# A change to a kernel

A Trainium2 kernel in Tile. Each change is traced through the code before it is run; then its result is given, and at the end why.

## The reference

~~~python
import math
import jax, jax.numpy as jnp
from jax import lax
import numpy as np
D_MODEL = 1024
BATCH = 1
SEQ = 1024
DEPTH = 2
N_A = DEPTH // 2
N_B = DEPTH - N_A
EXPAND = 2
A_WIDTH = EXPAND * D_MODEL
POOL_WINDOWS = (2, 4, 8, 16)
N_POOL_GROUPS = len(POOL_WINDOWS)
GROUP_WIDTH = A_WIDTH // N_POOL_GROUPS
HEAD_DIM = 64
N_HEADS = D_MODEL // HEAD_DIM
N_KV_HEADS = max(1, N_HEADS // 8)
GQA_GROUPS = N_HEADS // N_KV_HEADS
B_WIDTH = N_HEADS * HEAD_DIM
WINDOW = 128
BLOCK = 128
N_BUCKETS = 32
MAX_DISTANCE = 128
EPS = 1e-6
NEG_INF = -1e30
kernel_name = "yoco_pool_swa_sink_hybrid"
def rmsnorm(x, g):
    xf = x.astype(jnp.float32)
    y = xf * lax.rsqrt(jnp.mean(xf * xf, axis=-1, keepdims=True) + EPS)
    return y.astype(x.dtype) * g
def modulate(h, shift, scale):
    return h * (1 + scale[:, None, :]) + shift[:, None, :]
def t5_causal_buckets():
    i = np.arange(BLOCK)[:, None]
    j = np.arange(2 * BLOCK)[None, :]
    n = np.maximum(i + BLOCK - j, 0)
    max_exact = N_BUCKETS // 2
    large = max_exact + (np.log(np.maximum(n, 1) / max_exact) / math.log(MAX_DISTANCE / max_exact)
                         * (N_BUCKETS - max_exact)).astype(np.int32)
    large = np.minimum(large, N_BUCKETS - 1)
    return np.where(n < max_exact, n, large).astype(np.int32)
def band_mask(n_blocks):
    i = jnp.arange(BLOCK)[:, None]
    j = jnp.arange(2 * BLOCK)[None, :]
    rel = i + BLOCK - j
    band = (rel >= 0) & (rel < WINDOW)
    blk = jnp.arange(n_blocks)[:, None, None]
    return band[None] & ((blk > 0) | (j[None] >= BLOCK))
def causal_multiscale_pool(u):
    S = u.shape[1]
    uf = u.astype(jnp.float32)
    csp = jnp.pad(jnp.cumsum(uf, axis=1), ((0, 0), (1, 0), (0, 0)))
    t = jnp.arange(S)
    outs = []
    for g, w in enumerate(POOL_WINDOWS):
        c_g = csp[..., g * GROUP_WIDTH:(g + 1) * GROUP_WIDTH]
        upper = c_g[:, 1:]
        lower = jnp.pad(c_g, ((0, 0), (w, 0), (0, 0)))[:, 1:S + 1]
        count = jnp.minimum(t + 1, w).astype(jnp.float32)[None, :, None]
        outs.append((upper - lower) / count)
    return (jnp.concatenate(outs, axis=-1) - uf).astype(u.dtype)
def pool_mixer(h, w_in, w_group, scale, w_out):
    B, S, _ = h.shape
    u, z = jnp.split(h @ w_in, 2, axis=-1)
    p = causal_multiscale_pool(u).reshape(B, S, N_POOL_GROUPS, GROUP_WIDTH)
    y = jnp.einsum('bsgc,gcd->bsgd', p, w_group).reshape(B, S, A_WIDTH) * scale
    return (y * jax.nn.silu(z)) @ w_out
def shared_kv_blocks(x, c_act, kv_norm_g, kv_ada_w, kv_ada_b, w_kv):
    B, S, _ = x.shape
    nb = S // BLOCK
    shift, scale = jnp.split(c_act @ kv_ada_w + kv_ada_b, 2, axis=-1)
    hk = modulate(rmsnorm(x, kv_norm_g), shift, scale)
    kv = (hk @ w_kv).reshape(B, S, 2, N_KV_HEADS, HEAD_DIM)
    k, v = kv[:, :, 0], kv[:, :, 1]
    def to_band(t):
        prev = jnp.pad(t, ((0, 0), (BLOCK, 0), (0, 0), (0, 0)))[:, :S]
        prev = prev.reshape(B, nb, BLOCK, N_KV_HEADS, HEAD_DIM)
        cur = t.reshape(B, nb, BLOCK, N_KV_HEADS, HEAD_DIM)
        return jnp.concatenate([prev, cur], axis=2).transpose(1, 0, 2, 3, 4)
    return to_band(k), to_band(v)
def swa_sink_mixer(h, kb, vb, pos_bias, mask, w_in, sinks, w_out):
    B, S, _ = h.shape
    nb = S // BLOCK
    q, z = jnp.split(h @ w_in, 2, axis=-1)
    q = q * (HEAD_DIM ** -0.5)
    qb = q.reshape(B, nb, BLOCK, N_KV_HEADS, GQA_GROUPS, HEAD_DIM).transpose(1, 0, 2, 3, 4, 5)
    sink = sinks.astype(jnp.float32).reshape(N_KV_HEADS, GQA_GROUPS)[None, :, :, None, None]
    def block_fn(args):
        qn, kn, vn, mn = args
        s = jnp.einsum('bqhgd,bkhd->bhgqk', qn, kn).astype(jnp.float32) + pos_bias
        s = jnp.where(mn[None, None, None], s, NEG_INF)
        m = jnp.maximum(jnp.max(s, axis=-1, keepdims=True), sink)
        p = jnp.exp(s - m)
        p = p / (jnp.sum(p, axis=-1, keepdims=True) + jnp.exp(sink - m))
        return jnp.einsum('bhgqk,bkhd->bqhgd', p.astype(vn.dtype), vn)
    o = lax.map(block_fn, (qb, kb, vb, mask))
    o = o.transpose(1, 0, 2, 3, 4, 5).reshape(B, S, B_WIDTH)
    return (o * jax.nn.silu(z)) @ w_out
def setup_inputs(seed: int = 0) -> dict:
    key = jax.random.key(seed)
    ks = jax.random.split(key, 18)
    D, E, GW = D_MODEL, A_WIDTH, GROUP_WIDTH
    nrm = jax.random.normal
    f32 = jnp.float32
    return {
        "x": nrm(ks[0], (BATCH, SEQ, D), f32),
        "c": nrm(ks[1], (BATCH, D), f32),
        "norm_g": 1.0 + 0.05 * nrm(ks[2], (DEPTH, D), f32),
        "ada_w": 0.5 * D ** -0.5 * nrm(ks[3], (DEPTH, D, 3 * D), f32),
        "ada_b": 0.02 * nrm(ks[4], (DEPTH, 3 * D), f32),
        "a_w_in": D ** -0.5 * nrm(ks[5], (N_A, D, 2 * E), f32),
        "a_w_group": GW ** -0.5 * nrm(ks[6], (N_A, N_POOL_GROUPS, GW, GW), f32),
        "a_scale": 1.0 + 0.1 * nrm(ks[7], (N_A, E), f32),
        "a_w_out": E ** -0.5 * nrm(ks[8], (N_A, E, D), f32),
        "kv_norm_g": 1.0 + 0.05 * nrm(ks[9], (D,), f32),
        "kv_ada_w": 0.5 * D ** -0.5 * nrm(ks[10], (D, 2 * D), f32),
        "kv_ada_b": 0.02 * nrm(ks[11], (2 * D,), f32),
        "w_kv": D ** -0.5 * nrm(ks[12], (D, 2 * N_KV_HEADS * HEAD_DIM), f32),
        "b_w_in": D ** -0.5 * nrm(ks[13], (N_B, D, 2 * B_WIDTH), f32),
        "b_sinks": 0.5 * nrm(ks[14], (N_B, N_HEADS), f32),
        "b_w_out": B_WIDTH ** -0.5 * nrm(ks[15], (N_B, B_WIDTH, D), f32),
        "rel_bias": 0.5 * nrm(ks[16], (N_BUCKETS, N_HEADS), f32),
        "final_g": 1.0 + 0.05 * nrm(ks[17], (D,), f32),
    }
def reference(x, c, norm_g, ada_w, ada_b, a_w_in, a_w_group, a_scale, a_w_out,
              kv_norm_g, kv_ada_w, kv_ada_b, w_kv, b_w_in, b_sinks, b_w_out,
              rel_bias, final_g):
    S = x.shape[1]
    nb = S // BLOCK
    c_act = jax.nn.silu(c)
    buckets = t5_causal_buckets()
    pos_bias = rel_bias[buckets].astype(jnp.float32).transpose(2, 0, 1)
    pos_bias = pos_bias.reshape(N_KV_HEADS, GQA_GROUPS, BLOCK, 2 * BLOCK)[None]
    mask = band_mask(nb)
    kb = vb = None
    for l in range(DEPTH):
        shift, scale, gate = jnp.split(c_act @ ada_w[l] + ada_b[l], 3, axis=-1)
        if l < N_A:
            h = modulate(rmsnorm(x, norm_g[l]), shift, scale)
            y = pool_mixer(h, a_w_in[l], a_w_group[l], a_scale[l], a_w_out[l])
        else:
            if l == N_A:
                kb, vb = shared_kv_blocks(x, c_act, kv_norm_g, kv_ada_w, kv_ada_b, w_kv)
            j = l - N_A
            h = modulate(rmsnorm(x, norm_g[l]), shift, scale)
            y = swa_sink_mixer(h, kb, vb, pos_bias, mask, b_w_in[j], b_sinks[j], b_w_out[j])
        x = x + gate[:, None, :] * y
    return rmsnorm(x, final_g)
_drawn_inputs = setup_inputs
def setup_inputs(seed=0):
    import zlib
    import numpy as np
    out = dict(_drawn_inputs(seed))
    spreads = {}
    factors = {'norm_g': 3.9,
     'ada_b': 3.756,
     'a_scale': 2.896,
     'kv_norm_g': 8.0,
     'kv_ada_b': 8.0,
     'b_sinks': 64.0,
     'rel_bias': 3.267}
    for name, (base, spread) in spreads.items():
        noise = np.random.default_rng([zlib.crc32(name.encode()), seed]).standard_normal(out[name].shape)
        drawn = base * np.exp(spread * noise) if base else spread * noise
        out[name] = __import__('jax').numpy.asarray(drawn.astype(out[name].dtype))
    for name, factor in factors.items():
        out[name] = (out[name] * factor).astype(out[name].dtype)
    return out
~~~

## The kernel

This version passes the check below. Parts that the changes do not touch are left out, as marked.

~~~python
from contextlib import ExitStack
import sys
import numpy as np
from einops import rearrange as _rearrange
import concourse.bacc as _bacc
import concourse.bass as bass
import concourse.tile as _tile
from concourse import mybir
from concourse.bass_utils import run_bass_kernel_spmd as _run
from concourse.masks import make_identity
from concourse._compat import with_exitstack
F32 = mybir.dt.float32
# ... lines 13 to 16 left out
P = 128
D = 1024
T = 1024
H = 512
KT = D // P
WINDOWS = (2, 4, 8, 16)
EPS = 1e-6
NEG = -1e30
PAD = 16
C_ADAB, C_NG, C_KVB, C_KVG, C_ASC, C_FG, C_SINK = 0, 48, 64, 80, 88, 104, 112
NPACK = 128
LAGS = (6.2, 8.0)
GAPS = (6.9, 6.9, 6.6, 6.6, 6.6, 6.6, 6.6, 6.6)
FIRST = 3.2
PREP = (2.6, 4.0, 2.5)
# ... lines 32 to 41 stand in the diff
def lies(t):
    return t.rearrange("p (b c) -> p b c", b=2)
def apart(t):
    return t.rearrange("p (c b) -> p b c", b=2)
def moving(t):
    return t.rearrange("p (b c) -> p c b", b=2)
def lies_by_block(t):
    return t.rearrange("p (a b c) -> p a b c", b=2, c=P // 2)
def apart_by_block(t):
# ... lines 51 to 62 left out
PE, ACT, DVE, POOL, SP = ENGINES.values()
LAG = {PE: 0.25, ACT: 0.15, DVE: 0.12, POOL: 0.12, SP: 0.0}
class Tile:
    def __init__(self, home, steps, on):
        self.home, self.steps, self.on = home, steps, on
    def cut(self, on, name, *args, **kw):
        return Tile(self.home, (*self.steps, (name, args, kw)), on)
    def __getitem__(self, i):
        first, *rest = i if isinstance(i, tuple) else (i,)
        if self.on.shape[0] == 4 and first != slice(None):
            a, b, _ = first.indices(P)
            first = slice(a // 32, -(-b // 32))
        return self.cut(self.on[(first, *rest)], "__getitem__", i)
    def rearrange(self, how, **kw):
        return self.cut(_rearrange(self.on, how, **kw), "rearrange", how, **kw)
    def bitcast(self, dtype):
        return self.cut(self.on, "bitcast", dtype)
    def unsqueeze(self, i):
        return self.cut(np.expand_dims(self.on, i), "unsqueeze", i)
# ... lines 82 to 85 left out
        for name, args, kw in self.steps:
# ... lines 87 to 95 left out
        self.on = np.arange(rows * int(np.prod(shape[1:]))).reshape(rows, *shape[1:])
        self.ring = pool.rings.setdefault(kw["tag"], []) if "tag" in kw else None
        self.bufs = kw.get("bufs", pool.bufs)
# ... lines 99 to 127 left out
        self.work, self.pool, self.bufs, self.rings = work, pool, bufs, {}
    def tile(self, shape, dtype, **kw):
        home = Home(self, shape, dtype, kw)
        if not self.work.noting:
            home.place()
            home.real()
        return Tile(home, (), home.on)
# ... lines 135 to 144 left out
        self.at, self.engine, self.length, self.kb, self.f = at, engine, length, kb, f
        self.due, self.lag = due, LAG[engine]
        self.needs, self.next, self.held, self.done, self.ready = set(), [], False, None, 0.0
class Work:
# ... lines 149 to 159 left out
    def add(self, engine, name, frame, f, args, kw):
        self.count += 1
        line, file = frame.f_lineno, frame.f_code.co_filename
        outs = [kw["out"] if "out" in kw else args[0], kw.get("accum_out")]
        tiles = [a for a in (*args, *kw.values()) if isinstance(a, Tile)]
# ... lines 165 to 173 left out
        n.tiles = tiles
# ... lines 175 to 184 left out
def cost(engine, name, out, tiles, op):
    n = out.columns() if isinstance(out, Tile) else 0
    more = "scalar_tensor" in name or len(tiles) > 2 and engine == ACT
# ... lines 188 to 203 left out
def in_list(notes, begin):
# ... lines 205 to 230 left out
    def sooner(n, now):
        late = max(0.0, free[PE] - queue[-1].want) if queue else 0.0
# ... lines 233 to 247 left out
    for _ in notes:
# ... lines 249 to 264 left out
        (queue.pop() if n.engine == PE else waiting[n.engine].remove(n))
# ... lines 266 to 272 left out
        for m in n.next:
            left[m] -= 1
            m.ready = max(m.ready, n.done + (n.lag if m.engine != n.engine else 0.0))
            if not left[m] and m.engine != PE:
                waiting[m.engine].append(m)
    return sorted(notes, key=lambda n: (n.begin, n.at))
@with_exitstack
def trunk(ctx, tc, xT, x_again, c, pack, ada_first, ada_rest, wu0_in, wg0_in, wa, wg, wao, wkv,
# ... lines 281 to 283 left out
    def pool(name, bufs, on=ctx, **kw):
        return Pool(nc, on.enter_context(tc.tile_pool(name=name, bufs=bufs, **kw)), bufs)
# ... lines 286 to 288 left out
    hp = pool("hpool", 8)
    sp = pool("small", 2)
# ... lines 291 to 293 left out
    def bank(tag):
        return pp.tile([P, H], F32, tag=tag, name="ps_" + tag, bufs=BANKS[tag])
# ... lines 296 to 300 left out
    def half(q):
        return slice(q * H, (q + 1) * H)
    pk = cp.tile([P, NPACK], F32, name="pk")
    xt, xk = [], []
    def new_x():
        xt[:] = [xp.tile([P, 2, T], F32, tag="x", name="x", bufs=4) for _ in range(KT // 2)]
        xk[:] = [xt[k // 2][:, k % 2, :] for k in range(KT)]
# ... lines 308 to 332 left out
    def split_w(raw):
        wh = wp.tile([P, 1024], F32R, tag="wh", name="wh")
        nc.scalar.copy(out=wh, in_=raw)
        wl = wp.tile([P, 1024], F32R, tag="wl", name="wl")
        nc.vector.tensor_sub(out=wl, in0=raw, in1=wh.bitcast(F32))
        return wh, wl
    def fetch(*srcs):
        r = []
        for src in srcs:
            r.append(wp.tile([P, 1024], F32, tag="raw", name="raw"))
            nc.sync.dma_start(r[-1], src)
        return r
    def load_w(src):
        return split_w(*fetch(src))
    kept_w, turns = {}, [0]
    def keep(key, hi, lo, queue=nc.sync):
        kept_w[key] = [kp.tile([P, 1024], F32, name="kw") for _ in range(2)]
        for dst, src in zip(kept_w[key], (hi, lo)):
            queue.dma_start(dst, src.bitcast(F32))
# ... lines 352 to 355 left out
    def rstd_stats(sq, n, more=None):
# ... lines 357 to 377 left out
            sqh[q] = sp.tile([P, H], F32, tag="xn", name="sqh", bufs=5)
            nc.scalar.activation(sqh[q], xs, AF.Square)
        else:
            sq_t[n, q] = sp.tile([P, H], F32, tag="xn", name="sq", bufs=5)
            nc.scalar.activation(sq_t[n, q], xs, AF.Square)
    def square_a(n, q, add=None):
        if n:
            (add or nc.vector).tensor_add(out=sqh[q], in0=sqh[q], in1=sq_t.pop((n, q)))
    def square_add(n, q, add=None):
        square_s(n, q)
        square_a(n, q, add)
    def dense_mm(ps, w, off, acts, k, n):
        lh, ll = w[0][:, off + k * P:off + (k + 1) * P], w[1][:, off + k * P:off + (k + 1) * P]
        mm(ps, lh, acts(k, 0), start=k == 0, stop=False)
        mm(ps, lh, acts(k, 1), start=False, stop=False)
        mm(ps, ll, acts(k, 0), start=False, stop=k == n - 1)
    def passes(ps, w, off, acts, n, start=True, stop=True):
        ks = list(range(n)) if isinstance(n, int) else n
        for k in ks:
            lh = w[0][:, off + k * P:off + (k + 1) * P]
            ll = w[1][:, off + k * P:off + (k + 1) * P]
            for s, (lhs, hl) in enumerate(((lh, 0), (lh, 1), (ll, 0))):
                for q, p in ps:
                    mm(p, lhs, acts(k, hl, q), start=start and k == ks[0] and s == 0,
                       stop=stop and k == ks[-1] and s == 2)
    with ExitStack() as sa:
        ap = pool("apool", 1, sa)
        def tmp(n=PAD + T):
            return ap.tile([P, 2 * PAD + T], F32, tag="tmp", name="tmp", bufs=3)[:, :n]
        def unit(name, dtype=F32R, shape=(P, 2, 2, H)):
            return ap.tile(list(shape), dtype, tag="h", name=name, bufs=6)
        slots_at = []
        def slot(name):
            if not slots_at:
                slots_at.append(ap.tile([P, SLOT_FILL], F32, name="fill2"))
            return ap.tile([P, 2, H], F32R, tag="wo", name=name, bufs=4)
        dp = pool("dram", 1, sa, space=bass.MemoryType.DRAM)
        first_t = unit("first", F32, (P, 2, T))
        cact = ap.tile([P, T], F32, name="cact")
        raw0 = wp.tile([P, 1024], F32, tag="raw", name="raw")
        def ada_dot(raw, ca, col, bcol):
            nc.vector.tensor_tensor_reduce(
                out=raw, in0=raw, in1=ca, scale=0.5, scalar=pk[:, bcol:bcol + 1],
                op0=ALU.mult, op1=ALU.add, accum_out=adac[:, col:col + 1])
        rest_cols = ([(16 + i, C_ADAB + 16 + i) for i in range(8)]
                     + [(48 + i, C_KVB + i) for i in range(16)]
                     + [(24 + i, C_ADAB + 24 + i) for i in range(24)])
        rest_at = [0]
        def ada_step():
            if rest_at[0] < len(rest_cols):
                i = rest_at[0]
                raw = tmp()[:, :T]
                nc.sync.dma_start(raw, ada_rest[i])
                ada_dot(raw, cact, *rest_cols[i])
                rest_at[0] += 1
# ... lines 433 to 439 left out
        second_t = ap.tile([P, 2, T], F32, tag="szu", name="second", bufs=1)
# ... lines 441 to 444 left out
        raws, ads = {}, {}
        def fetch_c(ci):
            nc.sync.dma_start(wgr[:, ci, :], wg0_in[ci])
            if ci:
                raws[ci] = (wp.tile([P, 1024], F32, tag="raw", name="raw") if ci == 1
# ... lines 450 to 461 left out
        def split_wg(ci):
            raw, hi, lo = wgr[:, ci, :], *[t[:, ci, :] for t in wgs]
            nc.scalar.copy(out=hi, in_=raw)
            nc.vector.tensor_sub(out=lo, in0=raw, in1=hi.bitcast(F32))
        def split_wu(ci, cols=slice(0, T), high=nc.scalar.copy):
            if len(wus) <= ci:
                wus.append(hp.tile([P, 2, T], F32R, tag="h", name="wu"))
# ... lines 469 to 472 left out
        def join_mm(m, ps, ci, passes=(0, 1, 2)):
# ... lines 474 to 493 left out
        def block(k, q):
            c, i = k // 4, k % 4
            if (q, c) == (1, 0):
                if (k, q) not in blk_k:
                    t = slot("a21")
                    blk_k[k, q] = t[:, 0, :], t[:, 1, :]
            elif (k, q) not in blk_k:
                if (q, c, i // 2) not in blk:
                    blk[q, c, i // 2] = hp.tile([P, 2, 2, H], F32R, tag="h", name="ha")
                t = blk[q, c, i // 2]
                blk_k[k, q] = t[:, i % 2, 0, :], t[:, i % 2, 1, :]
            return blk_k[k, q]
# ... lines 506 to 509 left out
        def first_h(k, q):
            a, b, h, _ = first_parts(k, q)
# ... lines 512 to 514 left out
        def first_l(k, q):
            _, b, h, l = first_parts(k, q)
# ... lines 517 to 519 left out
        def first_mm(k, q, passes=(0, 1, 2)):
# ... lines 521 to 523 left out
            order = [(s, i) for s in passes for i in range(4)]
            if (k, q) == (KT - 1, 1):
                order.sort(key=lambda e: e[1])
            for s, i in order:
                w, hl = ((0, 0), (1, 0), (0, 1))[s]
# ... lines 529 to 580 left out
        nc.scalar.activation(ctanh, cact, AF.Tanh, scale=0.5)
# ... lines 582 to 625 left out
        nc.scalar.copy(out=rbs[0], in_=bc)
# ... lines 627 to 639 left out
        nc.scalar.copy(out=rbs[1], in_=bc)
# ... lines 641 to 646 left out
        late = [0]
# ... lines 648 to 667 left out
        def next_bank():
            i = ring[0]
            ring[0] += 1
            return bank(("d", "tp", "d", "o", "d", "S", "d", "S")[i % 8])
# ... lines 672 to 702 left out
        def pool_split(g, ct, u):
            cur = pooled(g, u)
            p = pts[ct] = xp.tile([P, 2, T], F32R, tag="x", name="p", bufs=4)
            hi, lo = p[:, 0, :], p[:, 1, :]
# ... lines 707 to 709 left out
        def sum_part(i, j, hl):
            return sums_t[i][j // 2][:, j % 2, hl, :]
        def block_sums(j):
            if j % 2 == 0:
                for i in range(4):
                    sums_t[i].append(hp.tile([P, 2, 2, H], F32R, tag="h", name="hs") if i == 0
# ... lines 716 to 720 left out
            add, sub = ALU.add, ALU.subtract
            parts = ((0, f22, f21, bs, f22, add, add), (2, f21, f11, None, f21, None, sub),
                     (1, f11, f22, b1, f11, sub, sub), (3, f12, f12, b2, f11, add, sub))
            for i, s, a, shift, b, op0, op1 in parts:
# ... lines 725 to 729 left out
                nc.scalar.copy(out=sum_part(i, j, 0), in_=s)
            for i, s, *_ in parts:
                nc.vector.tensor_sub(out=sum_part(i, j, 1), in0=s,
                                     in1=sum_part(i, j, 0).bitcast(F32))
        def weight_parts(raws):
            ws = [None] * 7
            def new(i):
                t = (wp.tile([P, 2, H], F32R, tag=("wh", "wl")[i in (1, 5)], name="ws")
                     if i in (0, 1, 4, 5) else slot("ws"))
                ws[i] = t
            for i in (0, 1, 2, 6, 3, 4, 5):
                new(i)
            full = lambda: sp.tile([P, H], F32, tag="xn", name="tw", bufs=5)
            b11, b21 = raws[0][:, half(0)], raws[0][:, half(1)]
            b12, b22 = raws[1][:, half(0)], raws[1][:, half(1)]
            def split(i, src):
                nc.scalar.copy(out=ws[i][:, 0, :], in_=src)
                nc.vector.tensor_sub(out=ws[i][:, 1, :], in0=src, in1=ws[i][:, 0, :].bitcast(F32))
# ... lines 748 to 752 left out
            yield ws
# ... lines 754 to 756 left out
            yield ws
# ... lines 758 to 760 left out
            yield ws
            split(4, diff(b22, b12))
            split(5, b22)
            split(6, t4)
            yield ws
        def weight_blocks(raws):
            return list(weight_parts(raws))[-1]
        def product(ps, w, acts, start):
            for k in range(4):
                lh, ll = w[:, 0, k * P:(k + 1) * P], w[:, 1, k * P:(k + 1) * P]
# ... lines 771 to 779 stand in the diff
                return ps
            a, e = next_bank(), next_bank()
            product(a, ws[0], b_acts(0, 0), True)
            b = seed(a)
            product(e, ws[1], s_acts(0), True)
            p5 = sp.tile([P, H], F32, tag="xn", name="p5", bufs=5)
            nc.scalar.copy(out=p5, in_=e)
            product(a, ws[2], s_acts(1), False)
            c = seed(a)
            product(b, ws[3], b_acts(0, 1), False)
            evac(0, 0, b, None)
            product(a, ws[4], s_acts(2), False)
            d = seed(a)
            evac(1, 1, a, p5)
            product(c, ws[5], s_acts(3), False)
            evac(1, 0, c, p5)
            product(d, ws[6], b_acts(1, 1), False)
            evac(0, 1, d, None)
        def take_u(u, q, ps, more):
            dst = u[:, PAD + q * H:PAD + (q + 1) * H]
            if more is None:
                nc.scalar.copy(out=dst, in_=ps)
            else:
                nc.vector.tensor_add(out=dst, in0=ps, in1=more)
        def take_z(sz, q, ps, more):
            if more is not None:
                nc.vector.tensor_add(out=ps, in0=ps, in1=more)
            to, ps = lies(sz[:, half(q)]), apart(ps)
            nc.scalar.activation(to, ps, AF.Tanh, scale=0.5)
            nc.vector.scalar_tensor_tensor(out=to, in0=to, scalar=1.0, in1=ps,
                                           op0=ALU.add, op1=ALU.mult)
        def residual(n, q, ps, col):
            xs = xk[n][:, half(q)]
            if q == 0:
# ... lines 814 to 820 stand in the diff
            gf = tmp()[:, :T] if ys[1] is None else ys[1]
            for q in range(2):
                nc.vector.scalar_tensor_tensor(
# ... lines 824 to 832 stand in the diff
        def take_first(i):
            u = first_u[i] = tmp(2 * PAD + T)
            for q in range(2):
                cs = slice(q * H // 2, (q + 1) * H // 2)
                nc.scalar.copy(out=lies(u)[:, :, cs], in_=apart(psu[i, q]))
            nc.scalar.copy(out=u[:, PAD + H - 1:PAD + H], in_=psu[i, 0][:, 0:1])
        def pool_first(i):
            u, p = first_u.pop(i), tmp()[:, :T]
            to = p.rearrange("p (q b c) -> p q b c", q=2, b=2)
            parts = lambda a: u[:, a:a + H].rearrange("p (q c) -> p q c", q=2)
            even, odd, ahead = [parts(a) for a in (0, PAD + H, PAD + H - 1)]
            nc.vector.tensor_sub(out=to[:, :, 0, :], in0=ahead, in1=even)
            nc.vector.tensor_sub(out=to[:, :, 1, :], in0=even, in1=odd)
            nc.sync.dma_start(kept_y[i], p)
        gate_tiles = [None]
        def gate_first(d):
            y = tmp()[:, :T]
            nc.sync.dma_start(y, kept_y[d])
            gated(d, ([y[:, half(q)] for q in range(2)], y), gate_tiles[0][:, d % 2, :])
        def z_first(d, ps):
            for q in range(2):
                take_z(gate_tiles[0][:, d, :], q, ps[q], None)
# ... lines 855 to 860 stand in the diff
        for g in range(1, 4):
# ... lines 862 to 867 stand in the diff
        pool_first(0)
        take_first(1)
        pool_first(1)
        ps0 = gemm_full(w, 0, z_acts, KT)
        w = load_w(wa[17])
        block_sums(1)
        block_sums(2)
        take_first(2)
        pool_first(2)
        take_first(3)
        ps1 = gemm_full(w, 0, z_acts, KT)
        made = weight_parts(fetch(wa[18], wa[19]))
        next(made)
        block_sums(3)
        next(made)
        gate_tiles[0] = sz_tile()
        z_first(0, ps0)
        pool_first(3)
        next(made)
        z_first(1, ps1)
        w_first = next(made)
# ... lines 889 to 922 stand in the diff
            if kind == "U":
                parts = []
                pair_products(w, lambda *args: parts.append(args))
                for t in (1, 0):
                    u = shifted()
                    for tt, q, ps, more in parts:
                        if tt == t:
                            take_u(u, q, ps, more)
                    pool_split(g, 2 * j + t, u)
            elif kind == "Z":
                gate_tiles[0] = sz = sz_tile()
# ... lines 934 to 1033 stand in the diff
                self.xn = {}
            def fold_h(self, k, f):
                if k % 2 == 0:
                    self.tiles.append(hp.tile([P, 2, 2, H], F32R, tag="h", name="hm"))
                a, b, h = self.args(k)
                self.xn[k] = f
                nc.vector.scalar_tensor_tensor(out=f, in0=xk[k][:, half(self.q)], scalar=a,
                                               in1=self.rb, op0=ALU.mult, op1=ALU.mult)
                nc.scalar.activation(h, f, AF.Identity, bias=b, scale=1.0)
            def fold_l(self, k):
                _, b, h = self.args(k)
                nc.vector.scalar_tensor_tensor(
                    out=self.tiles[k // 2][:, k % 2, 1, :], in0=self.xn.pop(k),
                    scalar=b, in1=h.bitcast(F32), op0=ALU.add, op1=ALU.subtract)
            def args(self, k):
                a, b = self.a0 + k, self.shift + k
                return acol[:, a:a + 1], adac[:, b:b + 1], self.tiles[k // 2][:, k % 2, 0, :]
            def __call__(self, k, i, q=0):
                return moving(self.tiles[k // 2][:, k % 2, i, :])
        rb = slot("rb")[:, 0, :].bitcast(F32)
        hk0 = Modulated(0, rb, 8, 48)
        h10 = Modulated(0, rb, 16, 24)
        got = {}
        plan = []
        def at(t, f, *args, due=12.0):
            plan.append((t, len(plan), f, args, due))
        def put(k, f, *args):
            got[k] = f(*args)
        def step_h(m, k):
            if k % 2 == 0:
                got["xn"] = tmp()
            m.fold_h(k, got["xn"][:, half(k % 2)])
# ... lines 1066 to 1094 stand in the diff
        def late_load(i):
            got["late", i] = tmp()[:, :T]
            nc.sync.dma_start(got["late", i], ada_rest[rest_at[0] + i])
        def late_dot(i):
            ada_dot(got.pop(("late", i)), cact, *rest_cols[rest_at[0] + i])
        row = kp.tile([KT, P], F32, name="row")
        n_late = len(rest_cols) - rest_at[0]
        for i in range(n_late):
            at(-0.6, late_load, i)
            at(4.2 + 1.35 * i, late_dot, i)
        at(9.0, lambda: nc.scalar.dma_start(row.rearrange("n p -> p n"), adac[:, 40:48]))
        at(NT - 0.01, lambda: put("st", rstd_stats, sqh[0], 4))
        at(2 * NT - 0.01, lambda: nc.scalar.copy(out=rb, in_=rstd_spread(got["st"], 4)))
        for i in range(16):
            m = (hk0, h10)[i // 8]
            t = 2 * NT + STEP[0] + STEP[1] * i
            at(t, step_h, m, i % 8, due=0.65 * (i % 8) - 0.5)
            at(t + STEP[2], m.fold_l, i % 8, due=0.65 * (i % 8) - 0.3)
        for j, w in enumerate(("wk", "wv")):
            for k in range(KT):
                def kv_mm(j, k, w):
                    if k == 0:
                        got["ps" + w] = bank("d")
                    dense_mm(got["ps" + w], got[w], 0, hk0, k, KT)
                at(NT * nl + NT * 2 * j + NT / 4 * k, kv_mm, j, k, w)
        for _, _, f, args, nc.due in sorted(plan, key=lambda e: e[:2]):
            f(*args)
# ... lines 1122 to 1129 left out
    class Buf:
        def __init__(self, make, ring=None, turns=0):
            self.make, self.tile, self.touched, self.parts = make, None, [], {}
            self.old = self.before = None
            if ring is not None:
# ... lines 1135 to 1164 left out
        for buf, _ in (*reads, *writes):
            touched.setdefault(buf, buf.touched)
            buf.touched.append(n)
        for buf, part in reads:
# ... lines 1169 to 1171 left out
        for buf, part in writes:
# ... lines 1173 to 1177 left out
    def in_order():
# ... lines 1179 to 1205 left out
        for _ in notes:
            best = None
            for e, some in waiting.items():
                if e == PE:
                    some = queue[-1:] if queue and not left[queue[-1]] else []
                if some:
                    begin = max(free[e], min(n.ready for n in some))
                    n = min((n for n in some if n.ready <= begin),
                            key=lambda n: (n.want, number[n]))
# ... lines 1215 to 1218 left out
            (queue.pop() if n.engine == PE else waiting[n.engine].remove(n))
            free[n.engine] = begin + n.length
            for m in n.next:
# ... lines 1222 to 1227 left out
                if not left[m] and m.engine != PE:
                    waiting[m.engine].append(m)
        return sorted(notes, key=lambda n: (n.begin, number[n]))
# ... lines 1231 to 1236 left out
    X = [there(x) for x in xk]
# ... lines 1238 to 1244 left out
    def dense_step(ps, w, off, acts, k, n, cols):
        ks = slice(off + k * P, off + (k + 1) * P)
# ... lines 1247 to 1255 left out
        ps = bank_of("d")
# ... lines 1257 to 1260 left out
    def keys(q, hk, ps=None):
# ... lines 1262 to 1282 left out
    def values(q, hk, ps=None):
# ... lines 1284 to 1345 left out
    def two_rows(b, kv):
        t = twos[b, kv] = tile_of("vd", bp, [P, 2, 2, 64], F32R, 4)
        def part(x, to):
            of, blk = slice(64 * x, 64 * x + 64), b - x
            note(SP, 0.35, lambda: nc.sync.dma_start(
                t()[to:to + 64, x].bitcast(F32), VS[of, 2 * blk + kv].bitcast(F32)),
                [(VSb, (blk // 4, 0)), (VSb, (blk // 4, 1))], [(t, (x, to))], 2.2)
# ... lines 1353 to 1355 left out
    def attend(q, r, b):
# ... lines 1357 to 1362 left out
        pt = tile_of("P", bp, [P, 4, P + 8], F32, 2)
# ... lines 1364 to 1367 left out
        ks = slice((b - 1) * P if b else 0, (b + 1) * P)
        k_on = [(t, (h, x)) for t in (KHb[kv], KLb[kv]) for h in range(2)
                for x in sorted({max(b - 1, 0) // 4, b // 4})]
        def scores(j):
            bk = bank_of("S")
            s = lambda: bk().rearrange("p (e c) -> p e c", e=2)
            lo = 0 if b else P
# ... lines 1375 to 1412 left out
        def turn():
            to = tp().rearrange("p (h i c) -> p i h c", h=2, i=4)
# ... lines 1415 to 1479 left out
        of = tile_of("of", bp, [P, 2 * P], F32, 1)
# ... lines 1481 to 1514 left out
        sq = tile_of("xn", sp, [P, H], F32, 5) if n else tile_of("rb1", bp, [P, H], F32, 1)
# ... lines 1516 to 1525 left out
            def tile(i, n):
                def done(ps):
                    note(DVE, 0.72, lambda: residual(n, q, ps(), 40), [(ps, 0)], x_on(n, q))
                    if part == 1:
                        note_square(n, q)
                return gemm_steps(w, i * 512, acts, 4, done)
# ... lines 1532 to 1544 left out
            def tile(i, n):
                xs = xk[n][:, H:T - LAST]
                on = [(X[n], 1)]
                def done(ps):
                    note(DVE, 0.6, lambda: nc.vector.scalar_tensor_tensor(
                        out=xs, in0=ps()[:, :H - LAST], scalar=adac[:, 40 + n:41 + n], in1=xs,
                        op0=ALU.mult, op1=ALU.add), [(ps, 0)], on)
                    if n == 0:
                        sqq[0] = tile_of("raw", wp, [P, 1024], F32R, 2)
                    t = sqq[0]
                    sq = lambda x: t().bitcast(F32)[:, x * H:x * H + H - LAST]
                    x = 1 if n else 0
                    note(ACT, 0.5, lambda: nc.scalar.activation(sq(x), xs, AF.Square),
                         on, [(t, x)])
                    if n:
                        note(DVE, 0.6, lambda: nc.vector.tensor_add(
                            out=sq(0), in0=sq(0), in1=sq(1)), [(t, 1)], [(t, 0)])
                    note(ACT, 0.5, lambda: nc.scalar.activation(
                        xs, xs, AF.Copy, scale=pk[:, C_FG + n:C_FG + n + 1]), (), on)
                return gemm_steps(last_w[n2], i * 512, acts, 4, done, H - LAST)
# ... lines 1565 to 1613 left out
        ps = end[n2]
# ... lines 1615 to 1667 left out
        if key in kept_w:
# ... lines 1669 to 1677 left out
        raw = tile_of("raw1", bp, [P, 1024], F32, 2)
        src = (wb if key[0] == "b" else wbo)[key[1:]]
# ... lines 1680 to 1705 left out
    def note_stats(sq, n, more=None):
# ... lines 1707 to 1738 left out
                bank_row, bc = bc, tile_of("xn", sp, [P, H], F32, 5)
                note(ACT, 0.55, lambda: nc.scalar.copy(
                    out=bc()[:, :n * P], in_=bank_row()[:, :n * P]), [(bank_row, 0)], [(bc, 0)])
            def tile(k, on=()):
                xs = xk[k][:, ts]
                if n == 4:
                    note(DVE, 0.8, lambda: nc.vector.scalar_tensor_tensor(
                        out=xs, in0=xs, scalar=pk[:, C_FG + k:C_FG + k + 1], in1=bc(),
                        op0=ALU.mult, op1=ALU.mult), [(bc, 0)], x_of(k), 5.0)
                elif k == KT - 1:
                    rb = tile_of("xn", sp, [P, H], F32, 5)
                    note(ACT, 0.55, lambda: nc.scalar.copy(
                        out=rb()[:, :n * P], in_=bc()[:, :n * P]), [(bc, 0), *on], [(rb, 0)])
                    note(POOL, 0.9, lambda: nc.gpsimd.tensor_mul(
                        out=xs, in0=xs, in1=rb()[:, :n * P]), [(rb, 0)], x_of(k))
                else:
                    note(DVE, 0.5, lambda: nc.vector.tensor_mul(
                        out=xs, in0=xs, in1=bc()[:, :n * P]), [(bc, 0), *on], x_of(k))
# ... lines 1757 to 1811 left out
        events.sort(key=lambda e: e[:2])
    def advance():
        t, _, gen = events.pop(0)
# ... lines 1815 to 1870 left out
    asked = [fetch_any(specs[i][0]) for i in srcs[1:2]]
# ... lines 1872 to 1877 left out
    for i, (src, run) in enumerate(specs):
# ... lines 1879 to 1908 left out
        cols(f(final_g)), np.repeat(f(b_sinks).reshape(1, 16), P, axis=0)], axis=1))
# ... lines 1910 to 1920 left out
        ada_rest=ct(np.concatenate([at0[2], kvt, at1], axis=0)),
# ... lines 1922 to 1925 left out
        wao=ct(w_o.reshape(2, 8, P, 8, P).transpose(3, 0, 2, 1, 4)).reshape(8, 2, P, 1024),
        wkv=ct(ntile(f(w_kv))).reshape(2, P, 1024),
        wb=ct(ntile(f(b_w_in)[0])).reshape(16, P, 1024),
# ... lines 1929 to 1948 left out
~~~

## The check

Each version is built for the chip and then run in the instruction-level simulator with its race detector on. The run must end, and the outputs must be finite and agree with the reference within bounds. A version can fail by a data race, a semaphore race, a deadlock, NaN or inf, wrong values, a read of memory that it has not written, or a refusal by the build. The simulator fills memory that was never written with NaN and refuses most reads of bytes that still belong to an earlier tile. Tile gives a tile its slot at its first write; tiles of one tag take their slots in the order in which the code first writes them, while other ready work may be reordered; a deadlock over slots is found when the kernel is built.

## Change 1, to the kernel above

~~~diff
--- before.py
+++ after.py
@@ -32,10 +32,9 @@
 FINISH = (1.0, 0.0)
 AFTER = (0.1, 0.8, 1.4)
 STEP = (1.0, 1.75, 2.1)
-LATE = 5
-ADA = (0, 0, 3, 6, 7, 6)
-BESIDE = 6
-JOBS = ("S", "SA", "SA", "SA", "SA", "", "SA", "", "SA", "")
+LATE = 2
+ADA = (1, 2, 2, 2)
+JOBS = ("SAASA", "SAASA", "SAA", "SA", "SA", "AA", "A", "A")
 LAST = P
 CONST_FILL = 44
 SLOT_FILL = 32
@@ -771,9 +770,10 @@
                 for s, (lhs, hl) in enumerate(((lh, 0), (lh, 1), (ll, 0))):
                     mm(ps, lhs, acts(k, hl), start=start and k == 0 and s == 0,
                        stop=k == 3 and s == 2, skip_group_check=True)
-        def pair_products(ws, evac):
-            b_acts = lambda q, c: lambda k, hl: moving(block(4 * c + k, q)[hl])
-            s_acts = lambda i: lambda k, hl: moving(sum_part(i, k, hl))
+        def pair_products(ws, evac, b_part=None, s_part=None):
+            b_part, s_part = b_part or (lambda k, q, hl: block(k, q)[hl]), s_part or sum_part
+            b_acts = lambda q, c: lambda k, hl: moving(b_part(4 * c + k, q, hl))
+            s_acts = lambda i: lambda k, hl: moving(s_part(i, k, hl))
             def seed(src):
                 ps = next_bank()
                 nc.scalar.copy(out=ps, in_=src)
@@ -814,7 +814,7 @@
                 xs, ps = lies(xs), apart(ps)
             nc.vector.scalar_tensor_tensor(out=xs, in0=ps, scalar=adac[:, col + n:col + n + 1],
                                            in1=xs, op0=ALU.mult, op1=ALU.add)
-        kept_g = [dp.tile([P, T], F32, name=f"kept_g{i}") for i in range(14)]
+        kept_g = [dp.tile([P, T], F32, name=f"kept_g{i}") for i in range(16)]
         kept_y = [dp.tile([P, T], F32, name=f"kept_y{i}") for i in range(4)]
         z_acts = lambda k, hl, q: moving(block(k, q)[hl])
         def gated(i, ys, sz):
@@ -824,9 +824,7 @@
                     out=lies(gf[:, half(q)]), in0=(apart if ys[1] is None else lies)(ys[0][q]),
                     scalar=asch[:, i:i + 1], in1=lies(sz[:, half(q)]),
                     op0=ALU.mult, op1=ALU.mult)
-            if i < 14:
-                nc.sync.dma_start(kept_g[i], gf)
-            return gf
+            nc.sync.dma_start(kept_g[i], gf)
         def sz_tile():
             return ap.tile([P, 2, T], F32, tag="szu", name="sz", bufs=1)
         first_u = {}
@@ -855,6 +853,10 @@
         def pair_w(kind, g, j):
             if kind == "Y":
                 return load_w(wg[g, j])
+            if kind == "H":
+                return load_w(wao[j, 1])
+            if kind == "O":
+                return weight_blocks(fetch(wao[j, 0], wao[4 + j, 0]))
             t = (16 if kind == "Z" else 0) + 4 * g + 2 * j
             return weight_blocks(fetch(wa[t], wa[t + 1]))
         steps = [("Z", 0, 1), ("U", 1, 0), ("U", 1, 1)]
@@ -862,6 +864,7 @@
             if g > 1:
                 steps += [("U", g, 0), ("U", g, 1)]
             steps += [("Z", g, 0), ("Y", g, 0), ("Z", g, 1), ("Y", g, 1)]
+        steps += [("O", 0, m) for m in range(4)] + [("H", 0, n) for n in range(KT)]
         w = split_w(*first_raw)
         block_sums(0)
         take_first(0)
@@ -889,34 +892,93 @@
         gate_first(0)
         gate_first(1)
         g_parts, g_units = {}, {}
-        def split_g(k, raws):
-            if k % 2 == 0:
-                g_units[0] = hp.tile([P, 2, 2, H], F32R, tag="h", name="gh")
-                if k < 12:
-                    g_units[1] = unit("gh")
-                elif k == 12:
-                    g_units[1] = ap.tile([P, 2, 2, H], F32R, tag="szu", name="gh", bufs=1)
-            for q in range(2):
-                t = slot("gh") if q == 1 and k >= 14 else g_units[q][:, k % 2]
-                g_parts[k, q] = t[:, 0, :], t[:, 1, :]
-                raw, hi, lo = raws[q], t[:, 0, :], t[:, 1, :]
-                nc.scalar.copy(out=hi, in_=raw)
-                nc.vector.tensor_sub(out=lo, in0=raw, in1=hi.bitcast(F32))
-        def gather(*ks):
-            for k in ks:
-                if k % 2 or k in (4, 6):
-                    raws = [sp.tile([P, H], F32, tag="xn", name="gr", bufs=5) for _ in range(2)]
-                    for q in range(2):
-                        nc.sync.dma_start(raws[q], kept_g[k][:, half(q)])
-                else:
-                    raw = tmp()[:, :T]
-                    nc.sync.dma_start(raw, kept_g[k])
-                    raws = [raw[:, half(q)] for q in range(2)]
-                split_g(k, raws)
+        def bring(k, q, tiles, j):
+            t = g_parts[k, q] = tiles[:, j % 2]
+            nc.sync.dma_start(t[:, 1, :].bitcast(F32), kept_g[k][:, half(q)])
+        def part(t):
+            lo = t[:, 1, :]
+            nc.scalar.copy(out=t[:, 0, :], in_=lo.bitcast(F32))
+            nc.vector.tensor_sub(out=lo, in0=lo.bitcast(F32), in1=t[:, 0, :].bitcast(F32))
+        g_sums = {}
+        kept_s = [[dp.tile([P, T], F32, name=f"kept_s{j}{i}") for i in range(2)]
+                  for j in range(4)]
+        def sum_up(j):
+            raws = [tmp()[:, :T] for _ in range(2)]
+            for raw, k in zip(raws, (j, 4 + j)):
+                nc.sync.dma_start(raw, kept_g[k])
+            s1, s2, s3, s0 = [raw[:, half(q)] for raw in raws for q in range(2)]
+            for out, a, b, op in ((s0, s0, s2, ALU.add), (s2, s2, s1, ALU.subtract),
+                                  (s1, s0, s1, ALU.subtract), (s3, s3, s1, ALU.subtract)):
+                nc.vector.tensor_tensor(out=out, in0=a, in1=b, op=op)
+            for to, raw in zip(kept_s[j], raws):
+                nc.sync.dma_start(to, raw)
+        def first_half():
+            for of, q, hall, on in ((0, 0, hp, g_parts), ((1, 1), 0, hp, g_sums),
+                                    ((0, 0), 1, None, g_sums), (4, 0, hp, g_parts),
+                                    ((0, 1), 2, None, g_sums), ((1, 0), 3, None, g_sums),
+                                    (4, 1, hp, g_parts)):
+                for j in range(4):
+                    if j % 2 == 0:
+                        tiles = (unit("gs") if hall is None else
+                                 hp.tile([P, 2, 2, H], F32R, tag="h", name="gb"))
+                    t = tiles[:, j % 2]
+                    if on is g_parts:
+                        on[of + j, q] = t
+                        src = kept_g[of + j][:, half(q)]
+                    else:
+                        on[q, j] = t
+                        src = kept_s[j][of[0]][:, half(of[1])]
+                    nc.sync.dma_start(t[:, 1, :].bitcast(F32), src)
+                    part(t)
+        def second_half():
+            for k in range(8, 16):
+                if k % 2 == 0:
+                    g_units.update({0: hp.tile([P, 2, 2, H], F32R, tag="h", name="gh"),
+                                    1: unit("gh")})
+                for q in range(2):
+                    bring(k, q, g_units[q], k)
+                    part(g_parts[k, q])
         def again_x(*ks):
             for k in ks:
                 for q in range(2):
                     nc.sync.dma_start(xk[k][:, half(q)], x_again[k * P:(k + 1) * P, half(q)])
+        ws, outs = {}, {}
+        staged = [1, 8, 9, 2, 3, 10, 11]
+        def ask():
+            if not jobs:
+                return
+            raw = tmp()[:, :1024]
+            kind = jobs.pop(0)
+            if kind == "A":
+                i = rest_at[0]
+                nc.sync.dma_start(raw, ada_rest[i])
+                rest_at[0] += 1
+                asked.append(lambda: ada_dot(raw, cact, *rest_cols[i]))
+            else:
+                i = staged.pop(0)
+                nc.sync.dma_start(raw, wb[i])
+                asked.append(lambda: stage_split(i, raw))
+        def stage_split(i, raw):
+            hi = stage_hi[i % 2].rearrange("p a c -> p (a c)")
+            nc.scalar.copy(out=hi, in_=raw)
+            lo = raw.bitcast(F32R)
+            nc.vector.tensor_sub(out=lo, in0=raw, in1=hi.bitcast(F32))
+            keep(("b", i), hi, lo)
+        def g_acts(k, hl, q):
+            return moving(g_parts[8 + k, q][:, hl, :])
+        def out_first(n, q, ps, more):
+            if more is not None:
+                nc.vector.tensor_add(out=ps, in0=ps, in1=more)
+            residual(n, q, ps, 16)
+        def out_second(n):
+            qs = (0, 1) if n < LATE else (0,)
+            got = [next_bank() for _ in qs]
+            passes([(q, got[q]) for q in qs], ws[n], 0, g_acts, KT)
+            for q in qs:
+                residual(n, q, got[q], 16)
+            for q in qs:
+                square_add(n, q)
+        jobs, asked = list("".join(JOBS)), []
         nxt = w_first
         for i, (kind, g, j) in enumerate(steps):
             w, nxt = nxt, pair_w(*steps[i + 1]) if i + 1 < len(steps) else None
@@ -934,100 +996,50 @@
                 pair_products(w, lambda t, q, ps, more: take_z(sz[:, t, :], q, ps, more))
                 for d in ((2, 3) if g == 0 else ()):
                     gate_first(d)
-                for _ in range(5 * j if 0 < g < 3 else 0):
+                for _ in range(((0, 0), (2, 5), (2, 5), (0, 0))[g][j]):
                     ada_step()
+                for i in (((), ()), ((), ()), ((0,), (1,)), ((2, 3), ()))[g][j]:
+                    sum_up(i)
                 if (g, j) == (3, 1):
-                    gather(0, 1, 2, 3)
+                    first_half()
+            elif kind == "O":
+                if j == 0:
+                    new_x()
+                again_x(j, 4 + j)
+                pair_products(w, lambda t, *args, j=j: out_first(j + 4 * t, *args),
+                              lambda k, q, hl: g_parts[k, q][:, hl, :],
+                              lambda i, k, hl: g_sums[i, k][:, hl, :])
+                for _ in range(ADA[j]):
+                    ada_step()
+                if j == 3:
+                    second_half()
+            elif kind == "H":
+                if j == 0:
+                    stage_hi = [slot("stage") for _ in range(2)]
+                    for _ in range(2):
+                        ask()
+                ws[j] = w
+                out_second(j)
+                for _ in JOBS[j]:
+                    asked.pop(0)()
+                    ask()
             else:
                 for t in range(2):
                     ps = gemm_full(w, t * 512, lambda k, hl, q: moving(pts[k][:, hl, :])[:, q * H // 2:(q + 1) * H // 2],
                                    [0, 1, 3, 2])
-                    gf = gated(4 * g + 2 * j + t, (ps, None), gate_tiles[0][:, t, :])
-                    if (g, j) == (3, 1):
-                        split_g(14 + t, [gf[:, half(q)] for q in range(2)])
-                for _ in range(2 if g < 3 else 0):
+                    gated(4 * g + 2 * j + t, (ps, None), gate_tiles[0][:, t, :])
+                for _ in range(2 if g < 3 else 3 * (1 - j)):
                     ada_step()
-        def half_w(n, hf):
-            return load_w(wao[n, hf])
-        def g_acts(hf):
-            return lambda k, hl, q: moving(g_parts[8 * hf + k, q][hl])
-        order = ([(0, 0), (1, 0), (0, 1), (1, 1)]
-                 + [(n, hf) for n in range(2, KT) for hf in range(2)])
-        ws, outs = {}, {}
-        staged = [1, 8, 9, 2, 3, 10, 11]
-        def ask():
-            if not jobs:
-                return
-            raw = tmp()[:, :1024]
-            kind = jobs.pop(0)
-            if kind == "A":
-                i = rest_at[0]
-                nc.gpsimd.dma_start(raw, ada_rest[i])
-                rest_at[0] += 1
-                asked.append(lambda: ada_dot(raw, cact, *rest_cols[i]))
-            else:
-                i = staged.pop(0)
-                nc.gpsimd.dma_start(raw, wb[i])
-                asked.append(lambda: stage_split(i, raw))
-        def stage_split(i, raw):
-            hi = stage_hi[i % 2].rearrange("p a c -> p (a c)")
-            nc.scalar.copy(out=hi, in_=raw)
-            lo = raw.bitcast(F32R)
-            nc.vector.tensor_sub(out=lo, in0=raw, in1=hi.bitcast(F32))
-            keep(("b", i), hi, lo, nc.gpsimd)
-        ws[0, 0] = half_w(0, 0)
-        gather(4, 5, 6, 7)
-        def out_half(i):
-            n, hf = order[i]
-            qs = (0, 1) if n < LATE else (0,)
-            if hf == 0:
-                outs[n] = [next_bank() for _ in qs]
-            passes([(q, outs[n][q]) for q in qs], ws[n, hf], 0, g_acts(hf), KT,
-                   hf == 0, hf == 1)
-            if hf == 1:
-                for q in qs:
-                    residual(n, q, outs[n][q], 16)
-                for q in qs:
-                    square_add(n, q)
-        raw = fetch(wao[order[1]])
-        for i in range(BESIDE):
-            ws[order[i + 1]] = split_w(*raw)
-            raw = fetch(wao[order[i + 2]])
-            if i == 0:
-                gather(8, 9)
-                new_x()
-                again_x(0)
-                gather(10, 11, 12, 13)
-            else:
-                again_x(i)
-            for _ in range(ADA[i]):
-                ada_step()
-            out_half(i)
-        stage_hi = [slot("stage") for _ in range(2)]
-        jobs, asked = list("".join(JOBS)), []
-        for _ in range(3):
-            ask()
-        for i in range(BESIDE, len(order)):
-            if i + 1 < len(order):
-                ws[order[i + 1]] = split_w(*raw)
-            if i + 2 < len(order):
-                raw = fetch(wao[order[i + 2]])
-            if i < KT:
-                again_x(i)
-            for _ in JOBS[i - BESIDE]:
-                asked.pop(0)()
-                ask()
-            out_half(i)
         assert not staged
         mod_scale(8, 56, C_KVG)
         mod_scale(16, 32, C_NG + 8)
         late = list(range(LATE, KT))[::-1]
         def last_chunk(i):
-            n, c = late[i // 4], i % 4
+            n, c = late[i // 2], i % 2
             if c == 0:
-                got[n] = bank(("S", "d")[i // 4 % 2])
-            passes([(1, got[n])], ws[n, c // 2], (c % 2) * 512,
-                   lambda k, hl, q: moving(g_parts[4 * c + k, q][hl]), 4, c == 0, c == 3)
+                got[n] = bank(("S", "d")[i // 2 % 2])
+            passes([(1, got[n])], ws[n], c * 512,
+                   lambda k, hl, q: g_acts(4 * c + k, hl, q), 4, c == 0, c == 1)
         class Modulated:
             def __init__(self, q, rb, a0, shift):
                 self.q, self.rb, self.a0, self.shift, self.tiles = q, rb, a0, shift, []
@@ -1066,29 +1078,29 @@
         def get_raw(key, src):
             lraw[key] = fetch(src)[0]
         def take_h(key):
-            w = (ws if isinstance(key, tuple) else got)[key] = [
+            w = (ws if isinstance(key, int) else got)[key] = [
                 wp.tile([P, 1024], F32R, tag=t, name=t) for t in ("wh", "wl")]
             nc.scalar.copy(out=w[0], in_=lraw[key])
         def take_l(key):
-            w = (ws if isinstance(key, tuple) else got)[key]
+            w = (ws if isinstance(key, int) else got)[key]
             nc.vector.tensor_sub(out=w[1], in0=lraw.pop(key), in1=w[0].bitcast(F32))
             if key in again:
                 keep(again[key], *w)
         lraw = {}
         again = {"wk": ("kv", 0), "wv": ("kv", 1), "wq": ("b", 0)}
         NT = 12 * 0.2157
-        nl = 4 * len(late)
-        weights = ([((n, hf), wao[n, hf]) for n in late[1:] for hf in range(2)]
+        nl = 2 * len(late)
+        weights = ([(n, wao[n, 1]) for n in late[1:]]
                    + [("wk", wkv[0]), ("wv", wkv[1]), ("wq", wb[0])])
         for i, (key, src) in enumerate(weights):
-            t = NT * 2 * (i + 1)
+            t = NT * 2 * i
             at(t - 4 * NT + 1.31 if i > 1 else -1.0, get_raw, key, src)
             at(t + 0.05, take_h, key, due=-0.2)
             at(t + 1.3, take_l, key, due=0.2)
         for i in range(nl):
             at(NT * i, last_chunk, i)
-            if i % 4 == 3:
-                t, n = NT * (i + 1), late[i // 4]
+            if i % 2 == 1:
+                t, n = NT * (i + 1), late[i // 2]
                 at(t + AFTER[0], lambda n: residual(n, 1, got[n], 16), n, due=3.0)
                 at(t + AFTER[1], square_s, n, 1, due=3.0)
                 at(t + AFTER[2], square_a, n, 1, due=3.0)
~~~

### Trace

1. The hunks in order:
 - Constants: LATE 5→2, new ADA and JOBS, BESIDE dropped.
 - `pair_products` gains `b_part` and `s_part`.
 - `kept_g` grows to 16 DRAM tiles, and `gated` always stores and returns nothing.
 - `pair_w` gains "H" (`wao[j, 1]`) and "O" (`wao[j, 0]`, `wao[4 + j, 0]`); 4 "O" and 8 "H" steps are appended.
 - `split_g` and `gather` go. `bring`, `part`, `kept_s`, `sum_up`, `first_half` and `second_half` come, on tags "h" (hp 8, unit 6) and "tmp" (3).
 - `out_first` and `out_second` replace `out_half`; `ask` moves from the gpsimd queue to sync.
 - The main loop gets new ada counts and the O and H branches.
 - The late part covers 6 tiles of 2 chunks, with integer keys in `ws`.

2. Jobs. JOBS spells 5+5+3+2+2+2+1+1 = 21 letters, 7 of them S and 14 A. `staged` has 7 entries, so `assert not staged` holds. Two asks precede the loop. The 21 pops each ask again until the list is empty, so every pop finds an entry. Ada columns: Z gives 2+5+2+5 = 14, Y gives 8+3 = 11, ADA 7, jobs 14, in all 46. The old version gave 10+8+22+6 = 46. The count left for `late_dot` is the same. Closed.

3. Who writes `kept_g` and `kept_s` before their reads? `sum_up(0)` runs after Z(2,0) and reads `kept_g[0]` and `kept_g[4]`. Index 4 comes from Y(1,0), index 7 from Y(1,1), and both steps precede Z(2,0). Indices 0 to 3 come from `gate_first`. `sum_up(2)` and `sum_up(3)` run after Z(3,0). `first_half` runs after Z(3,1), so all four `kept_s` pairs are written. `second_half` runs after O(3), after Y(3,1) stored 14 and 15. These are Tile tiles, so Tile's tracking puts the DMA waits in.

4. Do the slots suffice? `first_half` takes hp tiles for (0, q0), sum 0, (4, q0) and (4, q1): 4×2 = 8 of 8. Its unit tiles are for sums 1, 2 and 3: 3×2 = 6 of 6. It is called after the Z(3,1) products have been written in code, so the earlier readers of those slots come before. `second_half` takes 4 hp and 4 unit tiles after O(3), whose products are the last readers of the first set. No wait points forward. "tmp" holds two tiles in `sum_up` and two in the asks, of 3. "wo" serves 3 weight slots, then 2 stage slots, then `rb`. No new SBUF tag appears, and the new tiles keep the sizes and bufs that their tags already had, so no new space is taken.

5. Late weights. `late` is 7,6,5,4,3,2. `last_chunk(0)` uses `ws[7]` from the H loop. `ws[6]` still names an old tile, but `take_h` (0.05) and `take_l` (1.3) precede `last_chunk(2)` at 2·NT ≈ 5.2 in the sorted plan, and replace it. `nl` = 12 matches two chunks per tile. Closed.

6. Are the operands legal? `bring` and `first_half` write the low plane by DMA through `bitcast(F32)`, the source being F32, so no cast takes place. `part` copies it to the high plane, then subtracts into the low one in place, element over element. The engines used are ScalarE and VectorE on SBUF. `out_first` adds an SBUF tile to PSUM in place on VectorE, with one PSUM input and fp32 output; the PSUM page of the Trainium skill allows one PSUM tensor input and 4-byte writes.

7. Which blocks does `pair_products` ask for? `b_acts(0, 0)` asks for k 0..3 at q 0, `b_acts(0, 1)` for 4..7 at q 0, `b_acts(1, 1)` for 4..7 at q 1. `first_half` fills (0, 0), (4, 0) and (4, 1). They match. `out_first(j + 4 * t)` matches the pair `wao[j, 0]`, `wao[4 + j, 0]`.

8. Do the sums carry the right values? Let A(q,c) be the activation blocks: A11 = (q0, c0), A12 = (q0, c1), A21 = (q1, c0), A22 = (q1, c1). In `sum_up`, `raws` holds k = j (c0) and 4+j (c1), so `s1, s2, s3, s0` start as A11, A21, A12, A22. The operations, in order:
 - `(s0, s0, s2, ALU.add)`: s0 = A22 + A21.
 - `(s2, s2, s1, ALU.subtract)`: s2 = A21 − A11.
 - `(s1, s0, s1, ALU.subtract)`: s1 = A21 + A22 − A11.
 - `(s3, s3, s1, ALU.subtract)`: s3 = A12 − s1.
 The reads in `first_half` fetch (1,1) for sum 0, (0,0) for 1, (0,1) for 2 and (1,0) for 3, so placement is right.

9. Does sum 2 have the sign the weights want? `block_sums` has `(2, f21, f11, None, f21, None, sub)` in the order `i, s, a, shift, b, op0, op1`. The neighbouring entries read as (a op0 shift) op1 b: entry 1 is sum 0 − f11, entry 3 is f12 − sum 1. Entry 2 is thus f11 − f21, that is A11 − A21. The call issuing it is left out.

10. Check by algebra, with `split(4, diff(b22, b12))`. The body of `diff` is left out; its name and argument order read as b22 − b12. Bank `a` accumulates A11·B11, then sum 1 times `ws[2]`, with T2 = B22 − B12 + B11 in this scheme, then sum 2 times `ws[4]`. After the second product it holds A11·B11 + (A21 + A22 − A11)(B22 − B12 + B11), in which A11·(B22 − B12) appears with a minus sign and A21·(B22 − B12) with a plus. Outputs at q 1 must contain A21·B11 from block A21 on tile 0, and no A11 term at all. The third product has to be (A11 − A21)(B22 − B12). With s2 = A21 − A11 the stray terms double instead of cancelling.

11. Could another sign undo it? `weight_blocks` is the same function for U, Z and O, and `seed` and `product` are shared. The U and Z products pass with `block_sums`' order, so reversing `diff` would require f21 − f11 there, against the printed order. Nothing in `out_first` or `residual` negates. The bank feeds `d = seed(a)` and `evac(1, 1, a, p5)`, so outputs (0, 1) and (1, 1) are wrong: all of q = 1, tiles 0 to 7, for the first 8 k blocks. The error is 2·(A21 − A11)(B22 − B12), as large as the term itself, then gated into x and carried to the output.

12. Forecast: the build, slots, reads and order close on the printed lines, so no earlier stop is expected. The fault met is the reversed third sum in `sum_up`, present on every schedule and finite. It rests on the printed order in `block_sums` and on the algebra, with only the bodies of two helper lines unseen. Wrong values are expected.

Verdict before the run: it gives wrong values (chance of passing: 7 in 100).

### Result

The version gave wrong values.

~~~text
output 0 (1, 1024, 1024): relative error 8.110e-01 (under 2e-2 is asked for); farthest at (0, 608, 984): 5.9843430519104 for -5.551168918609619
~~~

## Trying a fix

Steps 8 to 11 found this: `sum_up` hands sum 2 over negated. The message's relative error 8.110e-01 and farthest point (0, 608, 984), row 608 in q = 1 and channel 984 in tile 7, fit. The repair must supply A11 − A21, as `block_sums` does.

~~~diff
--- before.py
+++ after.py
@@ -908,5 +908,5 @@
                 nc.sync.dma_start(raw, kept_g[k])
             s1, s2, s3, s0 = [raw[:, half(q)] for raw in raws for q in range(2)]
-            for out, a, b, op in ((s0, s0, s2, ALU.add), (s2, s2, s1, ALU.subtract),
+            for out, a, b, op in ((s0, s0, s2, ALU.add), (s2, s1, s2, ALU.subtract),
                                   (s1, s0, s1, ALU.subtract), (s3, s3, s1, ALU.subtract)):
                 nc.vector.tensor_tensor(out=out, in0=a, in1=b, op=op)
~~~

With the operands exchanged, s2 holds A11 − A21 while s1 still holds A11, so the third product cancels the stray terms and both q = 1 outputs close. The other three sums neither read the new s2 nor change. Writing over the second operand element by element is already done for s1 and s3. Slots, counts and waits stay the same. What remains is a second numerical fault hidden by the large error, or one in left-out lines; neither appears likely. Chance of passing: 92 in 100.

The patched version passed the check.

The run bears out that the exchanged operands give sum 2 the sign that the weights want. The patch cures the fault and gives up nothing of the change; no other printed sum needs mending. The patched version was not run on a chip. The forecast's "already done for s1 and s3" is false for s3: `(s3, s3, s1, ALU.subtract)` writes over its first operand.

## Why change 1 failed

A sum recomputed for shared weights must keep their sign. The rule comes from the code's own algebra: `product(a, ws[4], s_acts(2), False)` has to cancel the terms that `ws[2]` brings in. Before the change, `block_sums` supplied the sums that U and Z use, and the output projection ran through plain `passes` without sums. A chip would compute the same wrong sums, since this is plain arithmetic (not run).

The trace in hindsight. The forecast was right, for the right cause. Steps 8 to 10 decided it: the assignment order, the sign in `block_sums`, and the term that fails to cancel. The counts in step 2 recount correctly: 21 letters, 7 S, 14 A, and 46 columns in both versions.

Step 12 is false in "only the bodies of two helper lines unseen": besides `diff` and the call in `block_sums`, the lines that build `ws[0]` to `ws[3]` are left out too. Step 10 took T2 from the known scheme. Step 11 is loose in "as large as the term itself": the error that it writes out is twice the third product.

The patched version differs from the failing one in the order of two operands alone, and it passed. That settles the doubt: `diff(b22, b12)` and the printed order mean what steps 9 and 10 read into them. The build, slots and reads closed as steps 3 to 5 held.

To carry over. When a change recomputes the operand sums of a Strassen-like product elsewhere, compare each sum's sign with the original's operand order, and expand the bank that accumulates it to see that the unwanted terms cancel.
